# A change to a kernel

A Trainium2 kernel in raw Bass. Each change is traced through the code before it is run; then its result is given, and at the end why.

## The inputs

From the reference program:

~~~python
D_MODEL = 1024
BATCH = 1
SEQ = 256
DEPTH = 2
EPS = 1e-6
ROPE_THETA = 10000.0
N_BRANCH = 3
LRU_WIDTH = 512
LRU_BLOCKS = 8
LRU_BLOCK = LRU_WIDTH // LRU_BLOCKS
LRU_CONV = 4
LRU_C = 8.0
RET_HEADS = 8
RET_DK = 64
RET_DV = 64
RET_CHUNK = 128
MLA_HEADS = 8
MLA_Q_RANK = 384
MLA_KV_RANK = 256
MLA_NOPE = 64
MLA_ROPE = 32
MLA_V = 64
ATTN_BLOCK = 128
D_FF = 2816
FFN_CONV = 3
IN_SIZES = (LRU_WIDTH, LRU_WIDTH,
            RET_HEADS * RET_DK, RET_HEADS * RET_DK, RET_HEADS * RET_DV, RET_HEADS * RET_DV,
            MLA_Q_RANK, MLA_KV_RANK, MLA_ROPE,
            N_BRANCH * D_MODEL)
N_IN = (2 * LRU_WIDTH + 2 * RET_HEADS * RET_DK + 2 * RET_HEADS * RET_DV
        + MLA_Q_RANK + MLA_KV_RANK + MLA_ROPE + N_BRANCH * D_MODEL)
kernel_name = "hybrid_lru_retention_mla_convglu"
~~~

The reference program's inputs, by name, type and shape:

~~~text
x: float32 [1, 256, 1024]
c: float32 [1, 1024]
positions: int32 [1, 256]
ada_w: float32 [2, 1024, 6144]
ada_b: float32 [2, 6144]
mix_pre_g: float32 [2, 1024]
mix_post_g: float32 [2, 1024]
w_in: float32 [2, 1024, 6816]
lru_conv_w: float32 [2, 4, 512]
lru_conv_b: float32 [2, 512]
lru_wa: float32 [2, 8, 64, 64]
lru_ba: float32 [2, 512]
lru_wx: float32 [2, 8, 64, 64]
lru_bx: float32 [2, 512]
lru_lambda: float32 [2, 512]
lru_wo: float32 [2, 512, 1024]
ret_wo: float32 [2, 512, 1024]
mla_q_norm_g: float32 [2, 384]
mla_w_uq: float32 [2, 384, 768]
mla_kv_norm_g: float32 [2, 256]
mla_w_ukv: float32 [2, 256, 1024]
mla_wo: float32 [2, 512, 1024]
w_out: float32 [2, 1024, 1024]
ffn_pre_g: float32 [2, 1024]
ffn_post_g: float32 [2, 1024]
ffn_w_up: float32 [2, 1024, 5632]
ffn_conv_w: float32 [2, 3, 5632]
ffn_conv_b: float32 [2, 5632]
ffn_w_down: float32 [2, 2816, 1024]
~~~

## The kernel

This version passes the check below. Parts that the changes do not touch are left out, as marked.

~~~python
from contextlib import ExitStack
import numpy as np
import concourse.bass as bass
from concourse import mybir
P = 128
F32 = mybir.dt.float32
F32R = mybir.dt.float32r
I32 = mybir.dt.int32
ACT = mybir.ActivationFunctionType
ALU = mybir.AluOpType
AX_X = mybir.AxisListType.X
EPS = 1e-6
ROPE_THETA = 10000.0
LRU_C = 8.0
RING = 3
HEADS = 8
# ... lines 17 to 21 left out
    def at(self, l, k):
        return l * self.n + k
# ... lines 24 to 31 left out
        half = dim // 2
# ... lines 33 to 61 left out
NPAR = 2 * P + 48
def vectors(inputs):
    L = inputs["ada_b"].shape[0]
    packed = np.zeros((P, L, NPAR), np.float32)
# ... lines 66 to 75 left out
def trunk_kernel(nc, A, consts, out):
    L, N_ADA, D = A["ada_rows"].shape
    T = A["x"].shape[1]
    DK = D // P
    TC = T // P
    FF = A["ffn_w_down"].shape[1]
    NFF = FF // P
    W = A["lru_wo"].shape[1]
    WK = W // P
    QR = A["mla_w_uq"].shape[1]
    KVR = A["mla_w_ukv"].shape[1]
    QK, KVK = QR // P, KVR // P
    DQK = A["mla_w_uq"].shape[2] // HEADS
# ... lines 89 to 94 left out
    BW = 256
# ... lines 96 to 100 left out
    J = {}
    def block(name, src, k, cols):
        J[name] = len(mixer_blocks)
# ... lines 104 to 129 left out
    NM = len(mixer_blocks)
    PAIRS = NFF // 2
    NB = NM + 3 * PAIRS
    assert (NM, NB) == (40, 73)
    SLOT, order = [], list(range(RING))
# ... lines 135 to 146 stand in the diff
            return ctx.enter_context(nc.sbuf_tensor(name, shape, dt))
        def sem(name):
            return ctx.enter_context(nc.semaphore(name))
        def sig(name, per_layer):
            return Sig(sem(name), per_layer)
        PS = ctx.enter_context(nc.psum_tensor("banks", [P, 8, 512], F32))
        raw = sb("raw", [P, RING, 2048])
        w_hi = sb("w_hi", [P, RING, 2048], F32R)
        w_lo = sb("w_lo", [P, RING, 2048], F32R)
# ... lines 156 to 172 left out
        sums, part = sb("sums", [P, 2, TC, 2]), sb("part", [P, 2, TC])
# ... lines 174 to 182 left out
        tmp = sb("tmp", [P, 5, T])
# ... lines 184 to 190 left out
        oa_hi, oa_lo = sb("oa_hi", [P, 4, T], F32R), sb("oa_lo", [P, 4, T], F32R)
        ob_hi, ob_lo = sb("ob_hi", [P, 5, T], F32R), sb("ob_lo", [P, 5, T], F32R)
# ... lines 193 to 201 left out
        decay = cst[:, c0:c0 + HEADS * T].rearrange("p (h t) -> p h t", h=HEADS)
        mask = piece(c0 + HEADS * T, 3 * P)
        col = {**COL, "-8sp": P + 120, "8sp": P + 124}
        def PC(l, name, i=0, n=1):
            return par[:, l, col[name] + i:col[name] + i + n]
        raw_in = [sig(f"raw_in{s}", 16 * USES[s]) for s in range(RING)]
        hi_ready = sig("hi_ready", NB)
        lo_ready = sig("lo_ready", NB)
        blk_used = sig("blk_used", NB)
        NT = 3 * DK
        ADA0 = 2 * DK
        c_in, cst_in, pos_in, x_in, vec_in = (sem(n) for n in ("c_in", "cst_in", "pos_in", "x_in", "vec_in"))
        tables_in = sem("tables_in")
        ada_in = [sem(f"ada_in{i}") for i in range(ADA0 // 2 + 1)]
        cbc_ps, cbc_ev = sem("cbc_ps"), sem("cbc_ev")
        ada0_used, ada0_red, wbd_zero = sem("ada0_used"), sem("ada0_red"), sem("wbd_zero")
        mod0_evac, mod0_ready = sem("mod0_evac"), sem("mod0_ready")
        sig_c, c_ready, pro = sem("sig_c"), sem("c_ready"), sem("pro_dve")
        st_zero = sem("st_zero")
        ang_ready, trig_ready = sem("ang_ready"), sem("trig_ready")
        sp_a, sp_d = sem("sp_act"), sem("sp_dve")
        adw_in = [sem(f"adw_in{i}") for i in range(2)]
        ada_red = sig("ada_red", 2 * NT)
        tick, sp_tick = sem("pool_tick"), sem("sp_tick")
# ... lines 226 to 262 left out
        up_c0, up_c1, up_c = sig("up_c0", 2 * PAIRS), sig("up_c1", 2 * PAIRS), sig("up_c", 2 * PAIRS)
        f_gl, f_t, f_hi, f_lo = (sig(n, PAIRS) for n in ("f_gl", "f_t", "f_hi", "f_lo"))
        out_done = sem("out_done")
        def ada0_buf(t):
            def half(b, i):
                return b[:, 4 * i:4 * i + 4, :].rearrange("p a b -> p (a b)")
            return (raw[:, 1, 0:D], raw[:, 1, D:2 * D], raw[:, 2, 0:D], raw[:, 2, D:2 * D], half(EF, 0), half(EF, 1), half(AB, 0),
                    half(AB, 1), half(CD, 0), half(CD, 1), grow[:], half(h32, 1), adw[:, 0, :], adw[:, 1, :],
                    half(lat, 0), half(tmp, 0))[t]
        ON_PE = (0, 2, 8, 10)
        def ada0_landed(n):
            return (ada_in[n // 2], 32) if n < 14 else (ada_in[n - 7], 16)
# ... lines 275 to 298 stand in the diff
                v = v.rearrange("p (k n) -> p k n", k=QK)
                nope = v[:, :, 0:2 * P].rearrange("p k (h n) -> p k h n", h=4)
                odd, even = (v[:, :, 2 * P + 64 * i:2 * P + 64 * i + 64].rearrange("p k (h n) -> p k h n", h=2) for i in range(2))
            else:
                v = v.rearrange("p (k h n) -> p k h n", k=QK, h=4)
                nope, odd, even = v[:, :, :, 0:64], v[:, :, 1:4:2, 64:DQK], v[:, :, 0:4:2, 64:DQK]
            return [nope, odd, even]
# ... lines 306 to 308 left out
        def ffn_shape(t, slot, kind):
            k = 2 if kind == "down" else DK
            return t[:, slot, :].rearrange("p (k n) -> p k n", k=k)
        blk = ctx.enter_context(nc.Block())
        @blk.sync
        def _(sp):
            sp.dma_start(ccol[:, 0, :], A["c_cols"]).then_inc(c_in, 16)
            sp.dma_start(cst[:, 0:NFIRST], consts[:, 0:NFIRST]).then_inc(cst_in, 16)
            sp.dma_start(x[:], A["x"].rearrange("o (c p) d -> p (o c) d", p=P)).then_inc(x_in, 16)
            for n in range(ADA0):
                row = D * (n % 2) + P * (n // 2)
                src = A["ada_first"][ON_PE.index(n)] if n in ON_PE else A["ada_rows"][0, row:row + P, :]
                sp.dma_start(ada0_buf(n), src).then_inc(ada0_landed(n)[0], 16)
                if n == 3:
# ... lines 323 to 339 stand in the diff
                        sp.wait_ge(wbd_zero, 1)
                        for m, name in enumerate(("lru_wa", "lru_wx")):
                            for b in range(2):
                                blockw = A[name][bass.ds(l, 1)].rearrange("a (i b) h k -> (a b) h i k", b=2)[b]
# ... lines 344 to 362 stand in the diff
                sp.wait_ge(x_ready.s, x_ready.at(L, n + 1))
                sp.dma_start(out_v[:, c, cols], x[:, c, cols]).then_inc(out_done, 16)
            sp.wait_ge(out_done, 32 * TC)
        @blk.gpsimd
        def _(pool):
            pool.sem_inc(lo_ready.s, RING)
            pool.sem_inc(blk_used.s, RING)
# ... lines 370 to 373 left out
            def load(n, slot):
                pool.dma_start(adw[:, slot, :], ada_v[:, bass.ds(n + ADA0, 1), :].rearrange("p a d -> p (a d)")).then_inc(adw_in[slot], 16)
# ... lines 376 to 378 left out
            with pool.Fori(0, TILES // 2 - 1) as it:
                for slot in range(2):
                    pool.wait_ge(ada_red.s, it * 2 + (1 + slot))
# ... lines 382 to 384 left out
        def _(act):
# ... lines 386 to 390 left out
            for i in range(2):
                act.wait_ge(cbc_ps, i + 1)
                A_(cbc[:, 512 * i:512 * i + 512], PS[:, i, :], ACT.Copy).then_inc(cbc_ev, 1)
            act.wait_ge(x_in, 16)
            act.sem_inc(x_ready.s, 2 * TC)
            def sines(first):
                act.wait_ge(ang_ready, 1 + first // 2)
# ... lines 398 to 400 left out
                act.wait_ge(sp_d, 2)
                A_(spt[:, 2], spt[:, 1], ACT.Exp, scale=-1.0).then_inc(sp_a, 1)
# ... lines 403 to 437 stand in the diff
                junk = ((pbuf, ptb) if first else (lat, tmp))[c][:].rearrange("p a b -> p (a b)")[:, 0:512] if first else                     (lat, tmp)[c][:].rearrange("p a b -> p (a b)")[:, cols]
                act.wait_ge(x_ready.s, x_ready.at(l, 2 * n + half + 1))
                A_(junk, x[:, c, cols], ACT.Square, accum_out=sums[:, 0, c, half:half + 1]).then_inc(n_ss.s, 1)
                act.wait_ge(n_ss.s, n_ss.at(l, 2 * n + half + 1))
                if half == 0:
                    A_(part[:, 0, c:c + 1], sums[:, 0, c, 0:1], ACT.Identity, scale=1.0 / D, bias=eps).then_inc(n_pt.s, 1)
                else:
                    act.wait_ge(n_pt.s, n_pt.at(l, n + 1))
                    A_(st[:, 2 + c:3 + c], sums[:, 0, c, 1:2], ACT.Sqrt, scale=1.0 / D, bias=part[:, 0, c:c + 1]).then_inc(n_sq.s, 1)
            def modulate(l, n, c, half):
                cs = slice(P * c, P * c + P)
# ... lines 449 to 454 left out
            def h_high(l, n, c, half):
                cs, ks = slice(P * c, P * c + P), slice(4 * half, 4 * half + 4)
                act.wait_ge(n_ha.s, n_ha.at(l, h_step(l, n, c, half)))
                act.wait_ge(n_hd.s, n_hd.at(l, h_step(l, n, c, half)))
                A_(h_hi[:, ks, cs], h32[:, ks, cs], ACT.Copy).then_inc(n_hi.s, 1)
            def post_square(l, ph, c, half):
# ... lines 461 to 468 left out
                if half == 0:
                    A_(part[:, 1, c:c + 1], sums[:, 1, c, 0:1], ACT.Identity, scale=1.0 / D, bias=eps).then_inc(p_pt.s, 1)
                else:
                    act.wait_ge(p_pt.s, p_pt.at(l, n + 1))
                    A_(st[:, 8 + c:9 + c], sums[:, 1, c, 1:2], ACT.Sqrt, scale=1.0 / D,
                       bias=part[:, 1, c:c + 1]).then_inc(p_sq.s, 1)
# ... lines 475 to 508 left out
            def gate_rows(l, ph, i, bank):
                act.wait_ge(grow_ps.s, grow_ps.at(l, 2 * ph + i + 1))
                A_(grow[:, 512 * i:512 * i + 512], PS[:, bank, :], ACT.Copy).then_inc(grow_ev.s, 1)
            def flat2(t, i):
                return t[:, 2 * i:2 * i + 2, :].rearrange("p a b -> p (a b)")
# ... lines 514 to 530 left out
            for l in range(L):
# ... lines 532 to 664 left out
                def transposed(p):
# ... lines 666 to 668 left out
                    A_(ptb[:], PS[:, 3:5, 0:384], ACT.Copy).then_inc(s_tev.s, 1)
                def attended(c):
                    act.wait_ge(m_tp.s, m_tp.at(l, c + 1))
                    product_done(act, l, J[("gate", 0, 3)])
                    A_(oa_hi[:, :, P * c:P * c + P], PS[:, (3, 4)[c], :].rearrange("p (a b) -> p a b", a=4),
                       ACT.Copy).then_inc(m_ohi.s, 1)
                def lru_high():
                    act.wait_ge(l_o.s, l_o.at(l, 1))
                    A_(ob_hi[:, 0:4, :], EF[:, 4:8, :], ACT.Copy).then_inc(l_ohi.s, 1)
                def merged_hi(i):
# ... lines 679 to 683 left out
                    A_(flat2(ob_hi if i < 2 else oa_hi, i % 2), flat2(h32, i), ACT.Copy, scale=0.5).then_inc(m_hi.s, 1)
# ... lines 685 to 706 left out
                split_block(l, NM - 1)
                act.wait_ge(st_zero, 1)
                A_(st[:, 14:15], st[:, 12:13], ACT.Sqrt)
# ... lines 710 to 716 stand in the diff
                        a = A_(EF[:, 2 * part + b, :], PS[:, 4 + part, T * b:T * b + T], ACT.Identity,
                               scale=par[:, l, bass.ds(i * 2 + col["tap2"] + NFF * (1 - part) + b, 1)],
                               bias=par[:, l, bass.ds(i * 2 + col["ffn_conv_b"] + NFF * (1 - part) + b, 1)])
                    a.then_inc(up_c0.s, 1)
# ... lines 721 to 733 stand in the diff
                split_block(l, NM + 3)
                gelu(0)
# ... lines 736 to 742 stand in the diff
                    conv(i * 2 + 1, 1, i)
                    ffn_split(i, 1)
# ... lines 745 to 757 stand in the diff
                    split_block(l + 1, 0)
                half_end(l, 1, 0)
        @blk.vector
        def _(dve):
# ... lines 762 to 815 left out
            def ada_sum(l, n):
                dve.wait_ge(adw_in[n % 2], (l * NT + n // 2 + 1) * 16)
                V.scalar_tensor_tensor(adw[:, n % 2, :], adw[:, n % 2, :], 1.0, cbc[:], ALU.mult, ALU.mult,
                                       accum_out=mraw[:, n % NT:n % NT + 1]).then_inc(ada_red.s, 1)
            V.memset(st[:, 12:16], 0.0).then_inc(st_zero, 1)
            def split_lo(l, j, dst, whole, hi):
                dve.wait_ge(hi_ready.s, hi_ready.at(l, j + 1))
# ... lines 823 to 831 stand in the diff
                                    r[:, :, P:P + 32].unsqueeze(2).to_broadcast([P, DK, 4, 32]),
                                    h[:, :, P:2 * P].rearrange("p k (q n) -> p k q n", q=4),
# ... lines 834 to 854 stand in the diff
                V.reciprocal(st[:, 4 + c:5 + c], st[:, 2 + c:3 + c]).then_inc(n_rs.s, 1)
                dve.wait_ge(n_rs.s, n_rs.at(l, n + 1))
                V.tensor_scalar(diag[:, c, :], ident, st[:, 4 + c:5 + c], None, ALU.mult).then_inc(n_dg.s, 1)
            def shift_scale(l, ph):
                dve.wait_ge(ada_red.s, l * (2 * NT) + NT * ph)
# ... lines 860 to 864 left out
            def modulate(l, n, c, half):
                cs = slice(P * c, P * c + P)
# ... lines 867 to 872 left out
            def h_low(l, n, c, half):
                cs, ks = slice(P * c, P * c + P), slice(4 * half, 4 * half + 4)
                dve.wait_ge(n_hi.s, n_hi.at(l, h_step(l, n, c, half)))
                V.tensor_tensor(h_lo[:, ks, cs], h32[:, ks, cs], h_hi[:, ks, cs].bitcast(F32), ALU.subtract).then_inc(n_lo.s, 1)
            def gate_column(l, ph):
                dve.wait_ge(ada_red.s, l * (2 * NT) + (NT * ph + DK))
# ... lines 879 to 883 left out
            def gated(l, ph, c, half):
                cols = slice(512 * half, 512 * half + 512)
# ... lines 886 to 888 left out
                V.tensor_tensor(y, PS[:, 2 * c + half, :], grow[:, cols], ALU.mult).then_inc(p_y.s, 1)
            def residual(l, ph, c):
# ... lines 891 to 894 left out
                for half in range(2):
                    cols = slice(512 * half, 512 * half + 512)
# ... lines 897 to 900 left out
            def half_end(l, ph, first):
                last = l == L - 1 and ph == 1
# ... lines 903 to 936 left out
            def flat2(t, i):
                return t[:, 2 * i:2 * i + 2, :].rearrange("p a b -> p (a b)")
# ... lines 939 to 981 left out
            for l in range(L):
                def rope_bank(i):
                    return PS[:, (2, 4, 5, 0)[i], :].rearrange("p (a b) -> p a b", a=2)
                def rope_parts(i):
# ... lines 986 to 988 left out
                    two = tmp[:, 2 * (i % 2):2 * (i % 2) + 2, :]
# ... lines 990 to 1172 left out
                def attended_low(c):
                    dve.wait_ge(m_ohi.s, m_ohi.at(l, c + 1))
                    cs = slice(P * c, P * c + P)
# ... lines 1176 to 1194 left out
                def merged_lo(i):
                    dve.wait_ge(m_hi.s, m_hi.at(l, i + 1))
                    hi, lo = (ob_hi, ob_lo) if i < 2 else (oa_hi, oa_lo)
# ... lines 1198 to 1232 left out
                def conv(n, part, i, first=False):
                    dve.wait_ge(up_c0.s, up_c0.at(l, n + 1))
                    for tap in (1, 0):
                        d = 2 - tap
                        for b in range(2):
                            v = V.scalar_tensor_tensor(
                                EF[:, 2 * part + b, d:T], PS[:, 4 + part, T * b:T * b + T - d],
                                par[:, l, bass.ds(i * 2 + col[f"tap{tap}"] + NFF * (1 - part) + b, 1)],
                                EF[:, 2 * part + b, d:T], ALU.mult, ALU.add)
                        if tap == 1:
                            v.then_inc(up_c1.s, 1)
                            dve.wait_ge(up_c1.s, up_c1.at(l, n + 1))
                        else:
                            v.then_inc(up_c.s, 1)
                def hidden(i):
# ... lines 1248 to 1258 stand in the diff
                ada_sum(l, NT + 1)
                conv(0, 0, 0, first=True)
                split_block(l, NM + 3)
                ada_sum(l, NT + 2)
# ... lines 1263 to 1267 left out
                def ffn_sum(i, b):
                    dve.wait_ge(adw_in[b], i * 16 + ((l * NT + NT // 2 + 2) * 16))
                    V.scalar_tensor_tensor(adw[:, b, :], adw[:, b, :], 1.0, cbc[:], ALU.mult, ALU.mult,
                                           accum_out=mraw[:, bass.ds(i * 2 + (2 + b), 1)]).then_inc(ada_red.s, 1)
                def pair(i, with_sums):
# ... lines 1273 to 1279 left out
                    ffn_split(i, 2)
                    hidden_lo(i)
                    if with_sums:
                        ffn_sum(i, 1)
# ... lines 1284 to 1301 stand in the diff
            MM = nc.tensor.matmul
            def mm3(ps, w_pair, a_pair, first, last, weights_move=False):
                (wh, wl), (ah, al) = w_pair, a_pair
                for n, (w, a) in enumerate(((wh, al), (wl, ah), (wh, ah))):
                    lhs, rhs = (a, w) if weights_move else (w, a)
                    ins = MM(ps, lhs, rhs, start=first and n == 0, stop=last and n == 2)
                return ins
            pe.wait_ge(cst_in, 16)
            def flat2(t, i):
                return t[:, 2 * i:2 * i + 2, :].rearrange("p a b -> p (a b)")
            def to_features(l, n, c):
                pe.wait_ge(n_dg.s, n_dg.at(l, n + 1))
                for half in range(2):
                    for k in range(4):
                        kk = 4 * half + k
# ... lines 1317 to 1319 left out
            def gate_rows(l, ph, i, bank):
                pe.wait_ge(gcol_ready.s, gcol_ready.at(l, ph + 1))
                for k in range(4):
                    g = gcol[:, 4 * i + k:4 * i + k + 1].to_broadcast([P, P])
                    ins = MM(PS[:, bank, P * k:P * k + P], g, ident, start=True, stop=True)
                ins.then_inc(grow_ps.s, 1)
# ... lines 1326 to 1333 stand in the diff
                return h_hi[:, k, cs], h_lo[:, k, cs]
# ... lines 1335 to 1343 stand in the diff
                                  (wh[:, k, P * b:P * b + P], wl[:, k, P * b:P * b + P]), h_pair(k), k == 0, k == DK - 1)
                ins.then_inc(blk_used.s, 1)
# ... lines 1346 to 1366 left out
            for l in range(L):
                def v_product(c, i):
# ... lines 1369 to 1375 stand in the diff
                                  kk == 0, kk == DK - 1, weights_move=True)
                    if c == 1:
                        ins.then_inc(blk_used.s, 1)
# ... lines 1379 to 1391 left out
                def rotate(i):
# ... lines 1393 to 1397 left out
                    MM(PS[:, (2, 4, 5, 0)[i], :], rot_r, flat2(tmp, i % 2), start=True, stop=True).then_inc(rot_ps.s, 1)
# ... lines 1399 to 1474 left out
                ret_score(6)
                ret_score(7)
# ... lines 1477 to 1483 stand in the diff
                        pe.wait_ge(lg_ev.s, lg_ev.at(l, 1))
                    for t in range(3):
                        ps = PS[:, (2, 6)[i], T * t:T * t + T] if t < 2 else PS[:, 4, T * i:T * i + T]
                        cols = slice(P * t, P * t + P)
# ... lines 1488 to 1491 left out
                    ins.then_inc(blk_used.s, 1)
# ... lines 1493 to 1497 left out
                MM(PS[:, 5, :], center, flat2(tmp, 0), start=True, stop=True).then_inc(ry_ps.s, 1)
                uq(1)
                pe.wait_ge(ry_ev.s, ry_ev.at(l, 2))
# ... lines 1501 to 1507 stand in the diff
                        t = 2 * i + b
                        for k in range(KVK):
                            ins = mm3(PS[:, (2, 6)[i], T * b:T * b + T], (wh[:, k, 0, P * t:P * t + P], wl[:, k, 0, P * t:P * t + P]),
# ... lines 1511 to 1534 left out
                for c in range(TC):
                    pe.wait_ge(uk_ev.s, uk_ev.at(l, c + 1))
                    for k in range(KVK):
                        cs = slice(P * c, P * c + P)
                        ins = mm3(PS[:, (2, 6)[c], :], (wh[:, k, 1, :], wl[:, k, 1, :]),
                                  (ob_hi[:, QK + k, cs], ob_lo[:, QK + k, cs]), k == 0, k == KVK - 1, weights_move=True)
                    ins.then_inc(uv_ps.s if c == 0 else blk_used.s, 1)
# ... lines 1542 to 1559 left out
                def mla_av(p):
                    pe.wait_ge(s_tev.s, s_tev.at(l, p + 1))
                    v = CD[:, 4:8, :].rearrange("p (c a) b -> p c (a b)", c=2)
                    for h in (2 * p, 2 * p + 1):
                        pt, cols = ptb[:, h % 2, :], slice(64 * h, 64 * h + 64)
# ... lines 1565 to 1573 left out
                    ins.then_inc(m_tp.s, 1)
                def merge_y(b, i, wj):
# ... lines 1576 to 1582 stand in the diff
                        for k in range(WK):
                            ins = mm3(PS[:, 0, T * t:T * t + T], (wh[:, k, cols], wl[:, k, cols]), (oh[:, k, :], ol[:, k, :]),
                                      k == 0, k == WK - 1)
                    return ins
                def merge_gate(m):
                    gj = J[("gate", m // 4, m % 4)]
# ... lines 1589 to 1595 stand in the diff
                                      (wh[:, k, P * t:P * t + P], wl[:, k, P * t:P * t + P]), h_pair(k), k == 0, k == DK - 1)
                    ins.then_inc(blk_used.s if m % 2 == 0 else mg_ps.s, 1)
                def merge_product(m):
                    b, i = m // 4, m % 4
                    wj = J[("wo", b, i // 2)]
# ... lines 1601 to 1603 left out
                    if i % 2 == 0:
                        ready(l, wj)
                        merge_y(b, i, wj).then_inc(my_ps.s, 1)
                    else:
                        merge_y(b, i, wj).then_inc(blk_used.s, 2)
# ... lines 1609 to 1638 left out
                    merge_gate(m)
                    merge_product(m)
# ... lines 1641 to 1647 stand in the diff
                        for k in range(2):
                            kk = 2 * (i % 2) + k
                            ins = mm3(PS[:, 2 * c + half, :], (wh[:, k, ns], wl[:, k, ns]), (hi[:, kk, cs], lo[:, kk, cs]),
# ... lines 1651 to 1653 left out
                    if c == 1:
                        ins.then_inc(blk_used.s, 1)
# ... lines 1656 to 1663 left out
                def up_proj(n, part, slot, j_done):
                    pe.wait_ge(lo_ready.s, lo_ready.at(l, j_done))
                    wh, wl = ffn_shape(w_hi, slot, "up"), ffn_shape(w_lo, slot, "up")
                    for b in range(2):
                        for k in range(DK):
# ... lines 1669 to 1685 stand in the diff
                    if c == 1:
                        ins.then_inc(blk_used.s, 1)
                to_features(l, 3, 1)
# ... lines 1689 to 1697 stand in the diff
                    pe.wait_ge(up_c.s, up_c.at(l, i * 2))
                    up_proj(i * 2 + 1, 1, s_u, i * 3 + (RING + NM + 1))
                def pair(i, first):
                    up_pair(i)
# ... lines 1702 to 1718 stand in the diff
    return nc
_INS = ["x", "positions", "w_in", "lru_wa", "lru_wx", "lru_wo", "ret_wo", "mla_w_uq", "mla_w_ukv", "mla_wo", "w_out",
        "ffn_w_up", "ffn_w_down"]
# ... lines 1722 to 1742 left out
~~~

## The check

Each version is built for the chip and then run in the instruction-level simulator with its race detector on. The run must end, and the outputs must be finite and agree with the reference within bounds. A version can fail by a data race, a semaphore race, a deadlock, NaN or inf, wrong values, a read of memory that it has not written, or a refusal by the build. The simulator fills memory that was never written with NaN and refuses most reads of bytes that still belong to an earlier tile.

## Change 1, to the kernel above

~~~diff
--- before.py
+++ after.py
@@ -135,12 +135,17 @@
     for j in range(NB):
         SLOT.append(order.pop(1 if j in (J[("k", 0)], J[("lx", 0)]) else 0))
         order.append(SLOT[j])
-    assert SLOT[-RING:] == SLOT[:RING] == list(range(RING))
+    END = NB - 5
+    for j, like in ((END, 7), (END + 1, 6), (END + 2, 8), (END + 3, 7), (END + 4, 6)):
+        SLOT[j] = SLOT[NB - 3 - like]
+    assert SLOT[:RING] == list(range(RING)) and SLOT[-RING:] == [1, 2, 0]
     NTH = [SLOT[:j].count(SLOT[j]) for j in range(NB)]
     USES = [SLOT.count(s) for s in range(RING)]
     def previous(j):
         before = [b for b in range(j) if SLOT[b] == SLOT[j]]
-        return before[-1] if before else max(b for b in range(NB) if SLOT[b] == SLOT[j]) - NB
+        return before[-1] if before else max(b for b in range(NB) if SLOT[b] == (SLOT[j] + 1) % RING) - NB
+    def at_slot(l, j):
+        return (SLOT[j] + l) % RING
     ctx = ExitStack()
     with ctx:
         def sb(name, shape, dt=F32):
@@ -275,24 +280,27 @@
         ACT_BANK, DVE_BANK = ((4, 5), (0, 1)), ((6, 7), (3, 2))
         def h_step(l, n, c, half):
             return 2 * half + c + 1 if l == 0 and n < 2 else 2 * n + half + 1
+        def hidden_tile(i):
+            hi, lo, n = (ob_hi, ob_lo, 0) if i is PAIRS - 1 else (oa_hi, oa_lo, 2) if i is PAIRS - 2 else (oa_hi, oa_lo, 0)
+            return [t[:, n:n + 2, :].rearrange("p a b -> p (a b)") for t in (hi, lo)]
         def slot_in(j):
             return raw_in[SLOT[j]]
         def product_done(eng, l, j):
             eng.wait_ge(blk_used.s, blk_used.at(l, RING + j + 1))
         def gate_bank(m):
             return 4 if m == 0 else (6, 5)[m % 2]
-        def block_shape(t, j):
+        def block_shape(t, l, j):
             _, k, cols = mixer_blocks[j]
-            return t[:, SLOT[j], 0:k * cols].rearrange("p (k n) -> p k n", k=k)
-        def kv_parts(t, j, packed):
-            v = t[:, SLOT[j], :].bitcast(F32) if packed == "read" else t[:, SLOT[j], :]
+            return t[:, at_slot(l, j), 0:k * cols].rearrange("p (k n) -> p k n", k=k)
+        def kv_parts(t, l, j, packed):
+            v = t[:, at_slot(l, j), :].bitcast(F32) if packed == "read" else t[:, at_slot(l, j), :]
             if packed:
                 v = v.rearrange("p (k two h n) -> p k two h n", k=KVK, two=2, h=HEADS)
                 return [v[:, :, i] for i in range(2)]
             v = v.rearrange("p (k h two n) -> p k h two n", k=KVK, two=2, h=HEADS)
             return [v[:, :, :, i] for i in range(2)]
-        def uq_parts(t, j, packed):
-            v = t[:, SLOT[j], 0:QK * 4 * DQK]
+        def uq_parts(t, l, j, packed):
+            v = t[:, at_slot(l, j), 0:QK * 4 * DQK]
             if packed == "read":
                 v = v.bitcast(F32)
             if packed:
@@ -323,17 +331,18 @@
                     sp.dma_start(par[:], A["vectors"]).then_inc(vec_in, 16)
                 if n == 7:
                     j, (src, k, cols) = 0, mixer_blocks[0]
-                    sp.dma_start(block_shape(raw, j), src(0)).then_inc(slot_in(j).s, 16)
+                    sp.dma_start(block_shape(raw, 0, j), src(0)).then_inc(slot_in(j).s, 16)
             for l in range(L):
                 for j, (src, k, cols) in enumerate(mixer_blocks):
                     if l == 0 and j == 0:
                         continue
-                    sp.wait_ge(lo_ready.s, lo_ready.at(l, RING + previous(j) + 1))
+                    if l > 0 or previous(j) >= 0:
+                        sp.wait_ge(lo_ready.s, lo_ready.at(l, RING + previous(j) + 1))
                     if l == 0 and j in (1, 2):
                         sp.wait_ge(ada0_used, j)
                         sp.wait_ge(ada0_red, j)
                     sp.sem_inc(sp_tick, 1)
-                    sp.dma_start(block_shape(raw, j), src(l)).then_inc(slot_in(j).s, 16)
+                    sp.dma_start(block_shape(raw, l, j), src(l)).then_inc(slot_in(j).s, 16)
                     if l == 0 and j == 2:
                         sp.dma_start(pos_i, A["positions"][0, :].partition_broadcast(P)).then_inc(pos_in, 16)
                     if j == 4:
@@ -344,19 +353,26 @@
                                 sp.dma_start(wbd[64 * b:64 * b + 64, m, :, 64 * b:64 * b + 64], blockw).then_inc(wbd_in.s, 16)
                 def up(l, c0, n):
                     return A["ffn_w_up"][bass.ds(l, 1)].rearrange("a (k p) n -> p (a k) n", p=P)[:, :, bass.ds(c0, n)]
-                def load(j_wait, slot, kind, src):
+                def load(j_wait, j, kind, src):
                     sp.wait_ge(lo_ready.s, lo_ready.at(l, j_wait))
                     sp.sem_inc(sp_tick, 1)
-                    sp.dma_start(ffn_shape(raw, slot, kind), src).then_inc(raw_in[slot].s, 16)
-                load(NM + 1, SLOT[NM], "up", up(l, FF, BW))
-                load(NM + 2, SLOT[NM + 1], "up", up(l, 0, BW))
-                with sp.Fori(1, PAIRS) as i:
-                    load(3 * i + NM, SLOT[NM + 2], "up", up(l, i * BW + FF, BW))
-                    load(3 * i + NM + 1, SLOT[NM + 3], "up", up(l, i * BW, BW))
-                    down = A["ffn_w_down"][bass.ds(l, 1)].rearrange("a (k p) n -> p (a k) n", p=P)
-                    load(3 * i + NM + 2, SLOT[NM + 4], "down", down[:, bass.ds(2 * i - 2, 2), :])
+                    sp.dma_start(ffn_shape(raw, at_slot(l, j), kind), src).then_inc(raw_in[SLOT[j]].s, 16)
+                def load_last(j, kind, src):
+                    load(RING + previous(j) + 1, j, kind, src)
                 down = A["ffn_w_down"][bass.ds(l, 1)].rearrange("a (k p) n -> p (a k) n", p=P)
-                load(NB, SLOT[NB - 1], "down", down[:, 2 * PAIRS - 2:2 * PAIRS, :])
+                load(NM + 1, NM, "up", up(l, FF, BW))
+                load(NM + 2, NM + 1, "up", up(l, 0, BW))
+                with sp.Fori(1, PAIRS - 2) as i:
+                    load(3 * i + NM, NM + 2, "up", up(l, i * BW + FF, BW))
+                    load(3 * i + NM + 1, NM + 3, "up", up(l, i * BW, BW))
+                    down_i = A["ffn_w_down"][bass.ds(l, 1)].rearrange("a (k p) n -> p (a k) n", p=P)
+                    load(3 * i + NM + 2, NM + 4, "down", down_i[:, bass.ds(2 * i - 2, 2), :])
+                for j, i in ((END - 2, PAIRS - 2), (END, PAIRS - 1)):
+                    load_last(j, "up", up(l, i * BW + FF, BW))
+                    load_last(j + 1, "up", up(l, i * BW, BW))
+                for d in range(3):
+                    i = PAIRS - 3 + d
+                    load_last(END + 2 + d, "down", down[:, 2 * i:2 * i + 2, :])
             out_v = out.rearrange("o (c p) d -> p (o c) d", p=P)
             for n in range(2 * TC):
                 c, cols = n // 2, slice(512 * (n % 2), 512 * (n % 2) + 512)
@@ -403,35 +419,38 @@
             def softplus_log():
                 act.wait_ge(sp_d, 3)
                 A_(spt[:, 4], spt[:, 3], ACT.Ln).then_inc(sp_a, 1)
+            def slot_free(l, j):
+                if l > 0 or previous(j) >= 0:
+                    act.wait_ge(blk_used.s, blk_used.at(l, RING + previous(j) + 1))
             def split_hi(l, j, dst, src):
                 act.wait_ge(slot_in(j).s, slot_in(j).at(l, 16 * (NTH[j] + 1)))
-                act.wait_ge(blk_used.s, blk_used.at(l, RING + previous(j) + 1))
+                slot_free(l, j)
                 A_(dst, src, ACT.Copy).then_inc(hi_ready.s, 1)
             def split_block(l, j):
                 if j == J[("c", 2)]:
-                    r = block_shape(raw, j)
-                    d = w_hi[:, SLOT[j], :].rearrange("p (k n) -> p k n", k=DK)
+                    r = block_shape(raw, l, j)
+                    d = w_hi[:, at_slot(l, j), :].rearrange("p (k n) -> p k n", k=DK)
                     act.wait_ge(slot_in(j).s, slot_in(j).at(l, 16 * (NTH[j] + 1)))
-                    act.wait_ge(blk_used.s, blk_used.at(l, RING + previous(j) + 1))
+                    slot_free(l, j)
                     A_(d[:, :, 0:P], r[:, :, 0:P], ACT.Copy)
                     A_(d[:, :, P:2 * P].rearrange("p k (q n) -> p k q n", q=4),
                        r[:, :, P:P + 32].unsqueeze(2).to_broadcast([P, DK, 4, 32]), ACT.Copy).then_inc(hi_ready.s, 1)
                 elif j == J[("ukv", 0)]:
                     act.wait_ge(slot_in(j).s, slot_in(j).at(l, 16 * (NTH[j] + 1)))
-                    act.wait_ge(blk_used.s, blk_used.at(l, RING + previous(j) + 1))
-                    for d, r in zip(kv_parts(w_hi, j, True), kv_parts(raw, j, False)):
+                    slot_free(l, j)
+                    for d, r in zip(kv_parts(w_hi, l, j, True), kv_parts(raw, l, j, False)):
                         a = A_(d, r, ACT.Copy)
                     a.then_inc(hi_ready.s, 1)
                 elif j in (J[("uq", 0)], J[("uq", 1)]):
                     act.wait_ge(slot_in(j).s, slot_in(j).at(l, 16 * (NTH[j] + 1)))
-                    act.wait_ge(blk_used.s, blk_used.at(l, RING + previous(j) + 1))
-                    for d, r in zip(uq_parts(w_hi, j, True), uq_parts(raw, j, False)):
+                    slot_free(l, j)
+                    for d, r in zip(uq_parts(w_hi, l, j, True), uq_parts(raw, l, j, False)):
                         a = A_(d, r, ACT.Copy)
                     a.then_inc(hi_ready.s, 1)
                 elif j < NM:
-                    split_hi(l, j, block_shape(w_hi, j), block_shape(raw, j))
+                    split_hi(l, j, block_shape(w_hi, l, j), block_shape(raw, l, j))
                 else:
-                    split_hi(l, j, w_hi[:, SLOT[j], :], raw[:, SLOT[j], :])
+                    split_hi(l, j, w_hi[:, at_slot(l, j), :], raw[:, at_slot(l, j), :])
             def square(l, n, c, half):
                 cols = slice(512 * half, 512 * half + 512)
                 first = l == 0 and n < 2
@@ -710,7 +729,7 @@
                 split_block(l, NM)
                 half_end(l, 0, NM)
                 def conv(n, part, i, first=False):
-                    product_done(act, l, NM + part if first else i * 3 + (NM - 1 + part))
+                    product_done(act, l, NM + part if first else END + part if i is PAIRS - 1 else i * 3 + (NM - 1 + part))
                     if not first:
                         act.wait_ge(f_t.s, f_t.at(l, i))
                     for b in range(2):
@@ -721,13 +740,14 @@
                 def gelu(i):
                     act.wait_ge(up_c.s, up_c.at(l, i * 2 + 1))
                     A_(flat2(EF, 0), flat2(EF, 0), ACT.Gelu_apprx_tanh).then_inc(f_gl.s, 1)
-                def hidden_hi(i, half=0):
+                def hidden_hi(i):
                     act.wait_ge(f_t.s, f_t.at(l, i + 1))
-                    A_(flat2(oa_hi, half), flat2(tmp, 0), ACT.Copy).then_inc(f_hi.s, 1)
+                    A_(hidden_tile(i)[0], flat2(tmp, 0), ACT.Copy).then_inc(f_hi.s, 1)
                 def ffn_split(i, part):
-                    slot = SLOT[NM + 2 + part]
+                    slot = at_slot(l, NM + 2 + part)
                     j = i * 3 + (NM + 2 + part)
-                    act.wait_ge(raw_in[slot].s, raw_in[slot].at(l, i * 16 + 16 * (NTH[NM + 2 + part] + 1)))
+                    landed = slot_in(NM + 2 + part)
+                    act.wait_ge(landed.s, landed.at(l, i * 16 + 16 * (NTH[NM + 2 + part] + 1)))
                     act.wait_ge(blk_used.s, blk_used.at(l, j + 1))
                     A_(w_hi[:, slot, :], raw[:, slot, :], ACT.Copy).then_inc(hi_ready.s, 1)
                 conv(0, 0, 0, first=True)
@@ -736,7 +756,7 @@
                 conv(1, 1, 0, first=True)
                 split_block(l, NM + 4)
                 hidden_hi(0)
-                with act.Fori(1, PAIRS - 1) as i:
+                with act.Fori(1, PAIRS - 3) as i:
                     conv(i * 2, 0, i)
                     ffn_split(i, 0)
                     gelu(i)
@@ -745,13 +765,30 @@
                     ffn_split(i, 2)
                     product_done(act, l, i * 3 + (NM + 1))
                     hidden_hi(i)
-                i = PAIRS - 1
-                gate_rows(l, 1, 0, 6)
+                i = PAIRS - 3
                 conv(i * 2, 0, i)
-                ffn_split(i, 0)
+                split_block(l, END - 2)
                 gelu(i)
                 conv(i * 2 + 1, 1, i)
-                hidden_hi(i, 1)
+                split_block(l, END - 1)
+                product_done(act, l, i * 3 + (NM + 1))
+                hidden_hi(i)
+                i = PAIRS - 2
+                conv(i * 2, 0, i)
+                split_block(l, END)
+                gelu(i)
+                conv(i * 2 + 1, 1, i)
+                split_block(l, END + 1)
+                split_block(l, END + 2)
+                hidden_hi(i)
+                gate_rows(l, 1, 0, 6)
+                i = PAIRS - 1
+                conv(i * 2, 0, i)
+                split_block(l, END + 3)
+                gelu(i)
+                conv(i * 2 + 1, 1, i)
+                split_block(l, END + 4)
+                hidden_hi(i)
                 gate_rows(l, 1, 1, 6)
                 A_(st[:, 14:15], st[:, 12:13], ACT.Sqrt)
                 if l + 1 < L:
@@ -823,9 +860,9 @@
                 V.tensor_tensor(dst, whole, hi, ALU.subtract).then_inc(lo_ready.s, 1)
             def split_block(l, j):
                 if j == J[("c", 2)]:
-                    r = block_shape(raw, j)
-                    h = w_hi[:, SLOT[j], :].bitcast(F32).rearrange("p (k n) -> p k n", k=DK)
-                    d = w_lo[:, SLOT[j], :].rearrange("p (k n) -> p k n", k=DK)
+                    r = block_shape(raw, l, j)
+                    h = w_hi[:, at_slot(l, j), :].bitcast(F32).rearrange("p (k n) -> p k n", k=DK)
+                    d = w_lo[:, at_slot(l, j), :].rearrange("p (k n) -> p k n", k=DK)
                     dve.wait_ge(hi_ready.s, hi_ready.at(l, j + 1))
                     V.tensor_tensor(d[:, :, 0:P], r[:, :, 0:P], h[:, :, 0:P], ALU.subtract)
                     V.tensor_tensor(d[:, :, P:2 * P].rearrange("p k (q n) -> p k q n", q=4),
@@ -834,21 +871,21 @@
                                     ALU.subtract).then_inc(lo_ready.s, 1)
                 elif j == J[("ukv", 0)]:
                     dve.wait_ge(hi_ready.s, hi_ready.at(l, j + 1))
-                    for d, r, h in zip(kv_parts(w_lo, j, True), kv_parts(raw, j, False), kv_parts(w_hi, j, "read")):
+                    for d, r, h in zip(kv_parts(w_lo, l, j, True), kv_parts(raw, l, j, False), kv_parts(w_hi, l, j, "read")):
                         v = V.tensor_tensor(d, r, h, ALU.subtract)
                     v.then_inc(lo_ready.s, 1)
                 elif j in (J[("uq", 0)], J[("uq", 1)]):
                     dve.wait_ge(hi_ready.s, hi_ready.at(l, j + 1))
-                    for d, r, h in zip(uq_parts(w_lo, j, True), uq_parts(raw, j, False), uq_parts(w_hi, j, "read")):
+                    for d, r, h in zip(uq_parts(w_lo, l, j, True), uq_parts(raw, l, j, False), uq_parts(w_hi, l, j, "read")):
                         v = V.tensor_tensor(d, r, h, ALU.subtract)
                     v.then_inc(lo_ready.s, 1)
                 elif j < NM:
                     _, k, cols = mixer_blocks[j]
                     n = k * cols
-                    s = SLOT[j]
+                    s = at_slot(l, j)
                     split_lo(l, j, w_lo[:, s, 0:n], raw[:, s, 0:n], w_hi[:, s, 0:n].bitcast(F32))
                 else:
-                    s = SLOT[j]
+                    s = at_slot(l, j)
                     split_lo(l, j, w_lo[:, s, :], raw[:, s, :], w_hi[:, s, :].bitcast(F32))
             def inverse_rms(l, n, c):
                 dve.wait_ge(n_sq.s, n_sq.at(l, n + 1))
@@ -1248,11 +1285,12 @@
                     dve.wait_ge(f_gl.s, f_gl.at(l, i + 1))
                     dve.wait_ge(up_c.s, up_c.at(l, i * 2 + 2))
                     V.tensor_tensor(flat2(tmp, 0), flat2(EF, 1), flat2(EF, 0), ALU.mult).then_inc(f_t.s, 1)
-                def hidden_lo(i, half=0):
+                def hidden_lo(i):
                     dve.wait_ge(f_hi.s, f_hi.at(l, i + 1))
-                    V.tensor_tensor(flat2(oa_lo, half), flat2(tmp, 0), flat2(oa_hi, half).bitcast(F32), ALU.subtract).then_inc(f_lo.s, 1)
+                    hi, lo = hidden_tile(i)
+                    V.tensor_tensor(lo, flat2(tmp, 0), hi.bitcast(F32), ALU.subtract).then_inc(f_lo.s, 1)
                 def ffn_split(i, part):
-                    slot = SLOT[NM + 2 + part]
+                    slot = at_slot(l, NM + 2 + part)
                     dve.wait_ge(hi_ready.s, hi_ready.at(l, i * 3 + (NM + 3 + part)))
                     V.tensor_tensor(w_lo[:, slot, :], raw[:, slot, :], w_hi[:, slot, :].bitcast(F32), ALU.subtract).then_inc(lo_ready.s, 1)
                 ada_sum(l, NT)
@@ -1284,18 +1322,37 @@
                 with dve.Fori(1, 3) as i:
                     pair(i, True)
                 gate_column(l, 1)
-                with dve.Fori(3, PAIRS - 1) as i:
+                with dve.Fori(3, PAIRS - 3) as i:
                     pair(i, l + 1 < L)
+                def last_sums(first, last):
+                    if l + 1 < L:
+                        for n in range(2 * NT + first, 2 * NT + last):
+                            ada_sum(l, n)
+                i = PAIRS - 3
+                conv(i * 2, 0, i)
+                split_block(l, END - 2)
+                last_sums(-6, -5)
+                conv(i * 2 + 1, 1, i)
+                split_block(l, END - 1)
+                hidden(i)
+                hidden_lo(i)
+                last_sums(-5, -3)
+                i = PAIRS - 2
+                conv(i * 2, 0, i)
+                split_block(l, END)
+                conv(i * 2 + 1, 1, i)
+                split_block(l, END + 1)
+                hidden(i)
+                hidden_lo(i)
+                split_block(l, END + 2)
                 i = PAIRS - 1
                 conv(i * 2, 0, i)
-                ffn_split(i, 0)
-                if l + 1 < L:
-                    ada_sum(l, 2 * NT - 2)
+                split_block(l, END + 3)
                 conv(i * 2 + 1, 1, i)
                 hidden(i)
-                hidden_lo(i, 1)
-                if l + 1 < L:
-                    ada_sum(l, 2 * NT - 1)
+                hidden_lo(i)
+                split_block(l, END + 4)
+                last_sums(-3, 0)
                 half_end(l, 1, 0)
         @blk.tensor
         def _(pe):
@@ -1326,8 +1383,8 @@
             def keep_going(bank, count):
                 for _ in range(count):
                     MM(PS[:, bank, 0:2 * P], ident, cst[:, 0:2 * P], start=True, stop=True)
-            def weights(j):
-                return block_shape(w_hi, j), block_shape(w_lo, j)
+            def weights(l, j):
+                return block_shape(w_hi, l, j), block_shape(w_lo, l, j)
             def ready(l, j):
                 pe.wait_ge(lo_ready.s, lo_ready.at(l, RING + j + 1))
             def h_pair(k, cs=slice(0, T)):
@@ -1335,9 +1392,9 @@
             def two_tiles(l, j, bank):
                 ready(l, j)
                 if j == J[("c", 2)]:
-                    wh, wl = (t[:, SLOT[j], :].rearrange("p (k n) -> p k n", k=DK) for t in (w_hi, w_lo))
+                    wh, wl = (t[:, at_slot(l, j), :].rearrange("p (k n) -> p k n", k=DK) for t in (w_hi, w_lo))
                 else:
-                    wh, wl = weights(j)
+                    wh, wl = weights(l, j)
                 for b in range(2):
                     for k in range(DK):
                         ins = mm3(PS[:, bank, T * b:T * b + T],
@@ -1369,7 +1426,7 @@
                     j = J[("v", i)]
                     ready(l, j)
                     pe.wait_ge(n_lo.s, n_lo.at(l, h_step(l, c, c, i)))
-                    wh, wl = weights(j)
+                    wh, wl = weights(l, j)
                     for k in range(4):
                         kk = 4 * i + k
                         ins = mm3(PS[:, (6, 3)[c], :], (wh[:, k, :], wl[:, k, :]), h_pair(kk, slice(P * c, P * c + P)),
@@ -1477,7 +1534,7 @@
                 def uq(i):
                     j = J[("uq", i)]
                     ready(l, j)
-                    wh, wl = weights(j)
+                    wh, wl = weights(l, j)
                     sg = (g_ev, lg_ev)[i]
                     pe.wait_ge(sg.s, sg.at(l, 2))
                     if i == 0:
@@ -1501,7 +1558,7 @@
                 MM(PS[:, 0, :], center, flat2(tmp, 1), start=True, stop=True).then_inc(ry_ps.s, 1)
                 j = J[("ukv", 0)]
                 ready(l, j)
-                wh, wl = (t[:, SLOT[j], :].rearrange("p (k two n) -> p k two n", k=KVK, two=2) for t in (w_hi, w_lo))
+                wh, wl = (t[:, at_slot(l, j), :].rearrange("p (k two n) -> p k two n", k=KVK, two=2) for t in (w_hi, w_lo))
                 def uk(i):
                     pe.wait_ge(uq_ev.s, uq_ev.at(l, i + 1))
                     for b in range(2):
@@ -1576,7 +1633,7 @@
                     m = 4 * b + i
                     if m >= 1:
                         pe.wait_ge(mg_y.s, mg_y.at(l, m))
-                    wh, wl = weights(wj)
+                    wh, wl = weights(l, wj)
                     oh, ol = ((oa_hi, oa_lo), (ob_hi, ob_lo), (oa_hi, oa_lo))[b]
                     for t in range(2):
                         cols = slice(P * (2 * (i % 2) + t), P * (2 * (i % 2) + t) + P)
@@ -1589,7 +1646,7 @@
                     ready(l, gj)
                     sg, n = ((qt, 1), (r_o, 1), (uv_ev, 2), (mg_th, 2))[m] if m < 4 else (mg_th, m - 1)
                     pe.wait_ge(sg.s, sg.at(l, n))
-                    wh, wl = weights(gj)
+                    wh, wl = weights(l, gj)
                     for t in range(2):
                         for k in range(DK):
                             ins = mm3(PS[:, gate_bank(m), T * t:T * t + T],
@@ -1641,7 +1698,7 @@
                 pe.wait_ge(m_acc.s, m_acc.at(l, 12))
                 def out_proj(i, c):
                     hi, lo = (ob_hi, ob_lo) if i < 2 else (oa_hi, oa_lo)
-                    wh, wl = weights(J[("out", i)])
+                    wh, wl = weights(l, J[("out", i)])
                     cs = slice(P * c, P * c + P)
                     for half in range(2):
                         ns = slice(512 * half, 512 * half + 512)
@@ -1669,17 +1726,17 @@
                             ins = mm3(PS[:, 4 + part, T * b:T * b + T],
                                       (wh[:, k, P * b:P * b + P], wl[:, k, P * b:P * b + P]), h_pair(k), k == 0, k == DK - 1)
                     ins.then_inc(blk_used.s, 1)
-                def down_proj(i, slot, j_done, first, last, c, pair_half=0):
+                def down_proj(i, slot, j_done, first, last, c):
                     if c == 0:
                         pe.wait_ge(lo_ready.s, lo_ready.at(l, j_done))
                         pe.wait_ge(f_lo.s, f_lo.at(l, i + 1))
                     wh, wl = ffn_shape(w_hi, slot, "down"), ffn_shape(w_lo, slot, "down")
-                    cs = slice(P * c, P * c + P)
+                    hi, lo = hidden_tile(i)
                     for half in range(2):
                         ns = slice(512 * half, 512 * half + 512)
                         for k in range(2):
-                            kk = 2 * pair_half + k
-                            ins = mm3(PS[:, 2 * c + half, :], (wh[:, k, ns], wl[:, k, ns]), (oa_hi[:, kk, cs], oa_lo[:, kk, cs]),
+                            cs = slice(T * k + P * c, T * k + P * c + P)
+                            ins = mm3(PS[:, 2 * c + half, :], (wh[:, k, ns], wl[:, k, ns]), (hi[:, cs], lo[:, cs]),
                                       first and k == 0, last and k == 1, weights_move=True)
                         if last and (c, half) != (1, 1):
                             ins.then_inc(y_ps.s, 1)
@@ -1689,9 +1746,9 @@
                 pe.wait_ge(n_lo.s, n_lo.at(l, 6))
                 keep_going(4, 3)
                 pe.wait_ge(n_lo.s, n_lo.at(l, 8))
-                s_g, s_u, s_d = SLOT[NM + 2], SLOT[NM + 3], SLOT[NM + 4]
-                up_proj(0, 0, SLOT[NM], RING + NM + 1)
-                up_proj(1, 1, SLOT[NM + 1], RING + NM + 2)
+                s_g, s_u, s_d = (at_slot(l, NM + 2 + part) for part in range(3))
+                up_proj(0, 0, at_slot(l, NM), RING + NM + 1)
+                up_proj(1, 1, at_slot(l, NM + 1), RING + NM + 2)
                 def up_pair(i):
                     pe.wait_ge(up_c.s, up_c.at(l, i * 2 - 1))
                     up_proj(i * 2, 0, s_g, i * 3 + (RING + NM))
@@ -1702,17 +1759,25 @@
                     for c in range(TC):
                         down_proj(i - 1, s_d, i * 3 + (RING + NM + 2), first, False, c)
                 pair(1, True)
-                with pe.Fori(2, PAIRS - 1) as i:
+                with pe.Fori(2, PAIRS - 2) as i:
                     pair(i, False)
+                up_pair(PAIRS - 2)
                 i = PAIRS - 1
+                pe.wait_ge(up_c.s, up_c.at(l, i * 2 - 1))
                 gate_rows(l, 1, 0, 6)
-                up_pair(i)
+                up_proj(i * 2, 0, s_g, RING + END + 1)
+                pe.wait_ge(up_c.s, up_c.at(l, i * 2))
+                up_proj(i * 2 + 1, 1, s_u, RING + END + 2)
                 pe.wait_ge(grow_ev.s, grow_ev.at(l, 3))
                 gate_rows(l, 1, 1, 6)
-                for c in range(TC):
-                    down_proj(i - 1, s_d, i * 3 + (RING + NM + 2), False, False, c)
-                for c in range(TC):
-                    down_proj(i, SLOT[NB - 1], RING + NB, False, True, c, 1)
+                def last_down(d, c):
+                    down_proj(PAIRS - 3 + d, at_slot(l, END + 2 + d), RING + END + 3 + d, False, d == 2, c)
+                last_down(0, 0)
+                last_down(1, 0)
+                last_down(0, 1)
+                last_down(2, 0)
+                last_down(1, 1)
+                last_down(2, 1)
                 if l + 1 < L:
                     to_features(l + 1, 0, 0)
                     keep_going(0, 4)
~~~

### Trace

1. The diff in order.
- SLOT for blocks 68 to 72 is reassigned. `previous` wraps to another SLOT and `at_slot(l, j)` rotates the physical slot by layer.
- `hidden_tile` puts the hidden split of pairs 0 to 8 in `oa[0:2]`, pair 9 in `oa[2:4]` and pair 10 in `ob[0:2]`.
- `block_shape`, `kv_parts` and `uq_parts` take `l`, and all their callers follow.
- Sync: waits are skipped for the first blocks of layer 0, the loop runs pairs 1 to 8, then `load_last` issues 66 to 72. Semaphores remain `raw_in[SLOT[j]]`.
- Scalar: adds `slot_free` and unrolls pairs 8, 9 and 10.
- Vector: same unrolling, with `last_sums`.
- Tensor: the loop stops after pair 8, then both last ups run, then three down blocks interleave over c.

2. Slots. With NM=40, NB=73 and PAIRS=11, the old tail was SLOT[70..72]=0,1,2, and the cycle backwards gives 62=1, 63=2, 64=0, 65=1, 66=2, 67=0. END is 68. The overrides give 68=SLOT[63]=2, 69=SLOT[64]=0, 70=SLOT[62]=1, 71=SLOT[63]=2, 72=SLOT[64]=0. The assertion `SLOT[-RING:] == [1, 2, 0]` holds, so the build goes past it.

3. Predecessors inside a layer: 68 after 66, 69 after 67, 70 after 65, 71 after 68, 72 after 69. Are raw bytes overwritten early? `load_last(72)` waits `lo_ready` 3+69+1=73. The semaphore starts at 3, so blocks 0 to 69 are split by then. The raw bytes of slot 0 are free, and the same arithmetic closes 68 to 71.

4. Layer turn, bytes. Layer 1 block 0 sits in physical slot (0+1)%3=1, last held by block 70. `previous(0)` is the largest b with SLOT 1, 70-73=-3. Block 1 follows 71 (-2) and block 2 follows 72 (-1). The Sync wait for layer 1 block 0 is 73+3-3+1=74, hence 71 splits, 0 to 70. The split into `w_hi` waits `blk_used` 74, so `last_down(0, 1)` has finished. Bytes are ordered. In layer 0 the skipped waits had targets 1 to 3 on semaphores preset to 3, so nothing is lost there.

5. Tail order on Tensor: blocks 66, 67, 68, 69, then 70 at `last_down(0, 1)`, 71 at `last_down(1, 1)`, 72 at `last_down(2, 1)`. `blk_used` rises in block order. Does `conv` for pair 10 wait properly? `END + part` gives 68 and 69, its real products; pairs 8 and 9 use 3i+39, 63 and 66. Gate product 20 waits `up_c` 19, so conv 18 has read bank 4; product 21 waits `up_c` 20. Both PSUM reuses are covered.

6. Hang? Scalar's split of 71 needs 68 done, which needs its split and `up_c` 19, both earlier. The split of 72 needs 69 done, which needs `up_c` 20 (conv 19) and `lo_ready` 73, both ahead on Vector. Tensor's second `gate_rows` waits `grow_ev` 3, produced by Scalar before its conv 20. Scalar's first gate rows need `grow_ps` from Tensor after `up_c` 19. No cycle appears.

7. Hidden tiles. Pair 8 writes `oa[0:2]` after `product_done` of 3*8+41=65, the down block of pair 7. Pair 9 uses `oa[2:4]` and pair 10 `ob[0:2]`, last read by `out_proj` long before. `tmp` for pair 10 is written on Vector after `hidden_lo(9)`, which waited for Scalar's read. `down_proj` takes columns T*k+P*c of the flattened tile, equal to the former `[kk, cs]`. Sums: two fewer loop trips drop four, and -6 to -3 restore them; -2 and -1 follow. The count is 6.

8. Load completion semaphores. The physical slot now rotates, but the increment is `.then_inc(slot_in(j).s, 16)` with `slot_in(j)` returning `raw_in[SLOT[j]]`, unrotated. Can two loads on one of them be in flight together?
   - Layer 0 block 72 has SLOT 0: `raw_in[0]`, physical slot 0, issued once `lo_ready` reaches 73.
   - Layer 1 block 0 also has SLOT 0: `raw_in[0]`, physical slot 1, issued once `lo_ready` reaches 74.
   The step from 73 to 74 is Vector's `split_block(l, END + 2)`, the split of block 70, whose load is on `raw_in[1]`. It says nothing about the landing of 72.

9. Is there another wait that closes it? Between `load_last(72)` and the next `dma_start` Sync executes only the wait for 74 and `sem_inc(sp_tick, 1)`. Scalar waits for the landing of 72 in `split_block(l, END + 4)`, after conv 20, the split of 71, the gelu and conv 21. Vector's split of 70 precedes its conv 20 and needs only Scalar's split of 70. Hence no chain leads from the landing of 72 to the issue of layer 1 block 0. Being on one queue does not help: the Trainium skill's DMA page says completion is not FIFO per issuing engine and that two loads in flight sharing one semaphore can satisfy the earlier wait with the later one's increments.

10. The wait concerned. Scalar waits `raw_in[0]` at 16*(NTH[72]+1), which is 16*USES[0]. Before 72 lands in full, the total can reach that with some increments from 72 and the rest from layer 1 block 0. Scalar would then copy `raw` slot 0 while parts of block 72 are missing. In the former code the next load on a `raw_in` always waited for the split of the previous load on it, because semaphore and slot coincided.

11. The other two at the turn. Layer 1 block 1 uses `raw_in[1]` after 75, and the last user 70 is split. Layer 1 block 2 uses `raw_in[2]` after 76, and the last user 71 is split. Only `raw_in[0]` is exposed. Within a layer, each load on a semaphore waits for the split of its predecessor on the same SLOT, so those remain sound.

12. Weighing. Slots, bytes, tail order, banks and sums close. The shared `raw_in[0]` at the layer turn is unordered by program structure in every schedule, whether or not the simulated DMAs happen to land in order. The possible early read of `raw` is only its consequence. The forecast is a semaphore race at the end of layer 0: the wait for block 72 can be met by increments of the load for layer 1 block 0.

Verdict before the run: it fails with a semaphore race (chance of passing: 6 in 100).

### Result

The version failed with a semaphore race.

~~~text
SemaphoreRace: Activation (I-1125) waits for semaphore $100 raw_in0 >= 400, which can be met by SP (I-264) (incremented it to 400) and also by SP (I-267) (incremented it to 416): on hardware the wait may pass after either.
~~~

## Trying a fix

Steps 8 to 10 found this fault. Activation's wait for `raw_in0 >= 400` is the one for block 72 of layer 0. SP's I-264, reaching 400, loads block 72; SP's I-267, reaching 416, loads block 0 of layer 1. SP needs a wait on that landing between them.

~~~diff
--- before.py
+++ after.py
@@ -339,4 +339,6 @@
                     if l > 0 or previous(j) >= 0:
                         sp.wait_ge(lo_ready.s, lo_ready.at(l, RING + previous(j) + 1))
+                    if l > 0 and j == 0:
+                        sp.wait_ge(slot_in(j).s, slot_in(j).at(l, 0))
                     if l == 0 and j in (1, 2):
                         sp.wait_ge(ada0_used, j)
~~~

`slot_in(0).at(1, 0)` is 400, so the increment to 416 now follows every increment that Activation's wait counted. SP has already issued block 72 when it waits, so the new wait needs no other engine and cannot close a cycle. Blocks 1 and 2 of layer 1 already follow the splits of blocks 70 and 71. The rotated slots and the new tail order stay. The remaining risk is a second fault in left-out lines that this race hid. Chance of passing: 88 in 100.

The patched version passed the check.

The pass confirms that the landing of block 72 was the missing order in the simulator; the patched version was not run on a chip. The patch cures the fault and keeps the rotated slots. It gives up the overlap of the loads of block 72 and block 0 of layer 1. "SP needs a wait" is too narrow: a landing semaphore rotated with `at_slot(l, j)`, with its counts recomputed per layer, would make that order unnecessary.

## Why change 1 failed

For a wait for at least a count, an uncounted increment that can stand in for a counted one is safe only when it is ordered after the wait or after the increments that the wait counted. The Trainium skill's DMA page gives the hardware ground: two DMAs in flight on one semaphore can fill the count together before the first has landed. Before the change, slot and semaphore were one index, so the wait for the slot's last split protected both.

The trace in hindsight. Steps 8 to 10 decided it and hold: the unrotated `raw_in[0]`, the wait for 74, and the missing chain from the landing of block 72. Step 10 left 16*USES[0] unevaluated; the message's 400 makes USES[0] 25. Step 6 on the hang and step 7 on the hidden tiles are supported by the patched version passing with those lines unchanged; the failing result itself names only the semaphore.

To carry over. When a ring's buffer index is rotated per layer, check whether the DMA completion semaphore rotates with it. If it does not, and each load is waited for by a count of its own, each load must still be ordered after the landing of the previous load on that same semaphore, or after the wait for it, above all at the layer turn.
